# A change to a kernel

A Trainium2 kernel in raw Bass. Each change is traced through the code before it is run; then its result is given, and at the end why.

## The inputs

From the reference program:

~~~python
D_MODEL = 1024
BATCH = 1
SEQ = 256
DEPTH = 2
N_MEM = 256
D_MIX = D_MODEL
CONV_HEADS = 4
CONV_DIM = D_MIX // 4
CONV_WIDTH = 3
REC_HEADS = 4
REC_DIM = D_MIX // 2
REC_HEAD_DIM = REC_DIM // REC_HEADS
REC_EXPAND = 128
REC_FDIM = REC_HEADS * REC_EXPAND
CHUNK = 64
POOL_DIM = D_MIX - CONV_DIM - REC_DIM
POOL_WINDOWS = (2, 4, 8, 16)
POOL_GROUP = POOL_DIM // len(POOL_WINDOWS)
D_IN = 3 * CONV_DIM + 2 * REC_FDIM + 2 * REC_DIM + POOL_DIM
CA_HEADS = 4
CA_HEAD_DIM = D_MODEL // CA_HEADS
D_FF = 2816
ALPHA = (2.0 * DEPTH) ** 0.25
BETA = (8.0 * DEPTH) ** -0.25
LN_EPS = 1e-5
RMS_EPS = 1e-6
GRID_W = 64
CTX_LEN = 256
N_MIXERS = 2
N_HEADS = 8
N_KV_HEADS = 2
HEAD_DIM = D_MODEL // N_HEADS
KV_REP = N_HEADS // N_KV_HEADS
QKV_DIM = (N_HEADS + 2 * N_KV_HEADS) * HEAD_DIM
Q_BLOCK = 128
WINDOW = 128
ROPE_THETA = 10000.0
NEG_INF = -1e30
N_WINDOW_LAYERS = DEPTH // N_MIXERS
PEER_HEADS = 8
PEER_TOPK = 16
N_KEYS = 128
N_EXPERTS = N_KEYS * N_KEYS
PEER_QDIM = 256
def setup_inputs(seed=0):
    out = dict(first_inputs(seed))
    for name, value in second_inputs(seed + 1).items():
        if name != "x":
            out[name + "_2"] = value
    return out
def setup_inputs(seed=0):
    import zlib
    import numpy as np
    out = dict(_drawn_inputs(seed))
    spreads = {}
    factors = {'rec_norm_g': 8.0,
     'pool_scale': 7.025,
     'norm1_gain_2': 8.0,
     'norm2_gain_2': 4.326,
     'q_norm_gain_2': 8.0,
     'k_norm_gain_2': 8.0,
     'attn_sinks_2': 8.0}
    for name, (base, spread) in spreads.items():
        noise = np.random.default_rng([zlib.crc32(name.encode()), seed]).standard_normal(out[name].shape)
        drawn = base * np.exp(spread * noise) if base else spread * noise
        out[name] = __import__('jax').numpy.asarray(drawn.astype(out[name].dtype))
    for name, factor in factors.items():
        out[name] = (out[name] * factor).astype(out[name].dtype)
    return out
~~~

## The kernel

This version passes the check below. Parts that the changes do not touch are left out, as marked.

~~~python
from contextlib import ExitStack, contextmanager
import numpy as np
import concourse.bass as bass
from concourse import mybir
F32 = mybir.dt.float32
BF16 = mybir.dt.bfloat16
U32 = mybir.dt.uint32
U8 = mybir.dt.uint8
ALU = mybir.AluOpType
ACT = mybir.ActivationFunctionType
AX = mybir.AxisListType.X
P = 128
D = 1024
KT = D // P
T = 256
NB = T // P
L = 2
# ... lines 18 to 24 left out
CA_SCALE = 256.0 ** -0.5
HEADS = 8
GROUPS = 2
# ... lines 28 to 32 left out
TOPK = 16
SLOTS = PEER_H * TOPK
LOWEST = -3.0e38
NEG = -1e30
WR = 4
MIX_CHUNKS = 64
ADA_CHUNKS, QKV_CHUNKS, WO_CHUNKS, PQ_CHUNKS = 48, 12, 8, 16
MOD_ROWS = ADA_CHUNKS // WR
CTX_MOD_ROWS = 3
ROW_AT = 0, 1, 2, 4, 3, 5, 6, 7, 8, 9, 10, 11
FIRST_ADA = 12
ROW_TILES = ADA_CHUNKS - FIRST_ADA
# ... lines 45 to 50 stand in the diff
TURN_SLOTS = 2 * GR
FT_SLOTS = TURN_SLOTS // FT_STEP
URGENT_TILES, EARLY_TILES, G2_TILES = 4, 7, 8
ROW_LOADS = (FIRST_ADA - WR + QKV_CHUNKS + WO_CHUNKS + 2 * PQ_CHUNKS) // WR + CTX_MOD_ROWS + 1
# ... lines 55 to 64 left out
LAG = 4
FEW = 8
QUERY_PARTS = (0, 2), (2, 4), (4, 8), (8, 12), (12, 16)
QUERY_BANKS = 0, 1, 0, 1, 0
SCORE_AT = 0, 512, 0, 1024, 1536
LAST_PART = len(QUERY_PARTS) - 1
AHEAD_CHUNKS = QUERY_PARTS[LAST_PART][0]
LAST_QUERIES, PART_SCORES, PART_TAKES = (0, 1, 2, 3), (0, 5), ((0, 1), (5, 6))
ATT_SCORES, ATT_MAX, ATT_OVER = (8, 14, 20, 26), (13, 19, 25, 31), (15, 21, 27, 33)
ATT_PV, ATT_OUT = (19, 25, 31, 37), (23, 29, 35, 41)
# ... lines 75 to 100 left out
Q_SUMS, Q_NORM, Q_TURN, Q_READY = ((SLOTS + s, SLOTS + s + 11) for s in (68, 71, 77, 80))
# ... lines 102 to 119 left out
    at, out = 0, {}
# ... lines 121 to 126 left out
    def __init__(self, eng, refills=()):
        self.eng, self.refills, self.loops, self.count = eng, refills, [], {}
# ... lines 129 to 136 left out
    def skip(self, sem, by):
        self.count[sem.name] = self.count.get(sem.name, self.begin(sem.name)) + by
    def next(self, sem, by=1):
        self.skip(sem, by)
        return self.now(sem)
    def adds(self, sem, by=1):
        self.skip(sem, by)
        return by
# ... lines 145 to 155 left out
def program(nc, a, out):
    with ExitStack() as ctx:
        def sems(names):
            return [ctx.enter_context(nc.semaphore(n)) for n in names.split()]
        (consts_in, window_in, vecs_in, first_in, x_mem_masks_in, ctx_in, subk_in) = sems(
            "consts_in window_in vecs_in first_in x_mem_masks_in ctx_in subk_in")
        (chunk_done, gate_done, up_done, down_done) = sems(
            "chunk_done gate_done up_done down_done")
# ... lines 164 to 182 left out
        (qkv_taken, qk_sq_done, qk_ms_done, qk_std_done, rot_done, rot_taken, roped) = sems(
            "qkv_taken qk_sq_done qk_ms_done qk_std_done rot_done rot_taken roped")
        (s_done, s_max, sink_exp, s_exp, s_prob, pt_done, pt_taken, pv_done, pv_taken, x_added) = sems(
            "s_done s_max sink_exp s_exp s_prob pt_done pt_taken pv_done pv_taken x_added")
# ... lines 187 to 201 left out
        early_in = sems(" ".join(f"early_in_{s}" for s in range(WR)))
# ... lines 203 to 206 left out
        oq_std, oq_taken, oq_roped, new_done = square_done, square_pairs, resid_pairs, mean_done
# ... lines 208 to 211 left out
        def sb(name, cols, dt=F32):
            return ctx.enter_context(nc.sbuf_tensor(name, [P, cols], dt))
        def view(tile, at, *dims):
            n = int(np.prod(dims))
            names = [f"d{i}" for i in range(len(dims))]
            if len(dims) == 1:
                return tile[:, at:at + n]
            return tile[:, at:at + n].rearrange(f"p ({' '.join(names)}) -> p {' '.join(names)}",
                                                **dict(zip(names[1:], dims[1:])))
# ... lines 221 to 227 left out
        rows = view(ring, 0, GR, D)
        fw = view(ring, GR * D, 2, 3, D)
        wring = view(sb("wring", WR * D), 0, WR, D)
        keys_t = view(sb("keys_t", GROUPS * 2 * T), 0, GROUPS, 2 * T)
        vals_tile = sb("vals", 4 * T)
        vals = view(vals_tile, 0, 4, GROUPS * P)
# ... lines 234 to 258 left out
        eps = sb("eps", 2)
# ... lines 260 to 263 left out
        arena = sb("arena", 19044)
# ... lines 265 to 269 left out
        ident, mean_d, rot = const("ident"), const("mean_d"), const("rot")
        cos, sin, restart, iota = const("cos"), const("sin"), const("restart"), const("iota")
        rcount = const("rcount", 2, T)
        ALL, FIRST_BLOCK, LAST_BLOCK = slice(0, T), slice(0, P), slice(P, T)
# ... lines 274 to 305 left out
        h2 = view(arena, 2048, KT, T)
# ... lines 307 to 318 left out
        o_t = view(arena, 11264, HEADS, T)
        pq_t = view(arena, 4096, 16, T)
        pq_b = view(arena, 4096, 16, P)
        probs_b = view(arena, 4096, 2, 2 * T)
        pt_b = view(arena, 5120, 4, 2 * P)
# ... lines 324 to 330 stand in the diff
        rope_tm = [[rope_first[:, 0, :], rope_first[:, 1, :]], [rope_last[:, 0, :], rope_last[:, 1, :]]]
        gain_tm = rope_first[:, 2, :]
# ... lines 333 to 343 stand in the diff
            view(arena, at, D) for at in (14848, 15872, 13824)]
# ... lines 345 to 357 left out
        ps_b = ctx.enter_context(nc.psum_tensor("ps_b", [P, 1024], F32))
        ps_c = ctx.enter_context(nc.psum_tensor("ps_c", [P, 512], F32))
        ps_d = ctx.enter_context(nc.psum_tensor("ps_d", [P, 512], F32))
# ... lines 361 to 380 left out
        NORM_BANK = 3
# ... lines 382 to 392 left out
        def _(eng):
# ... lines 394 to 398 left out
            def chunk_loads(src, at, n, first=0):
                turns = n // WR
                per = {f"weights_{s}": 16 for s in range(WR)}
                if turns > 2:
                    with sp.loop(turns, chunk_done=WR, **per) as i:
                        for s in range(WR):
                            load(s, src[bass.ds(i * WR + (at + s), 1), :, :].rearrange("a p c -> (a p) c"))
                else:
                    for j in range(n):
                        load((first + j) % WR, src[bass.ds(at + j, 1), :, :].rearrange("a p c -> (a p) c"))
# ... lines 409 to 471 left out
            def ring_loads(l, at):
                for i, c in enumerate(RING[l]):
                    load((LAST_WRING + i) % WR, a["second_w"][at + QKV_CHUNKS + c])
                eng.wait_ge(chunk_done, sp.now(chunk_done, -WR))
            def query_loads(l, at, i0, i1):
                for i in range(i0, i1):
                    eng.dma_start(pairs[query_place(l, i)],
# ... lines 479 to 492 stand in the diff
            eng.dma_start(mod_tm[0:2 * ADA_CHUNKS, :], mod_rows.rearrange("c (j t) -> (c j) t", t=P)).then_inc(
                mod_tm_in, 16)
            for i in KEPT_DEAD:
                kept_load(0, FIRST_ADA, i)
# ... lines 497 to 508 left out
            eng.dma_start(window, a["window"]).then_inc(window_in, 16)
            eng.dma_start(rope_last, a["rope"][:, 3:5, :]).then_inc(window_in, 16)
            for i, q_place in enumerate(q_places):
                if i == Q_FREE:
                    eng.wait_ge(dot_done, OWN_FREE + 1)
                    eng.dma_start(rope_first, a["rope"][:, 0:3, :]).then_inc(window_in, 16)
                eng.dma_start(q_place, a["second_w"][LAYER_1 + ADA_CHUNKS + WR + i]).then_inc(q_in, 16)
            at = LAYER_1 + ADA_CHUNKS
            eng.wait_ge(dot_done, N_PAIRS)
            for i in KEPT_EARLY:
                kept_load(1, at, i)
# ... lines 520 to 526 stand in the diff
            for i in range(WR):
                load(i, a["second_w"][at + QKV_CHUNKS + WR + i])
# ... lines 529 to 537 left out
            eng.wait_ge(x_final, sp.next(x_final, KT + (L * NB - 1) * KT))
            eng.dma_start(out[:, :, FIRST_BLOCK], x_t[:, :, FIRST_BLOCK]).then_inc(stored, 16)
# ... lines 540 to 603 left out
        def _(eng):
            pe = Lane(eng)
            mm = nc.tensor.matmul
            def chunk(s):
                eng.wait_ge(weights_in[s], pe.next(weights_in[s], 16))
                return wring[:, s, :]
            def acc_groups(src, cols=ALL, ready=None, at=0, inside=None):
                for j in range(KT):
                    if inside:
                        inside(j)
                    w = chunk((j + at) % WR)
                    for k in range(KT):
                        if ready and j == 0:
                            ready(k)
                        ins = mm(acc_t[:, j, cols], w[:, k * P:(k + 1) * P], src[:, k, cols], start=k == 0,
                                 stop=k == KT - 1)
                    ins.then_inc(chunk_done, pe.adds(chunk_done))
            def fm_group(c, bank, src, act_ready=None, between=None):
                for t in range(2):
                    if t and between:
                        between()
                    w = chunk((c + t) % WR)
                    for k in range(KT):
                        if t == 0 and act_ready:
                            act_ready(k)
                        ins = mm(bank[:, t * T:(t + 1) * T], w[:, k * P:(k + 1) * P], src[:, k, :],
                                 start=k == 0, stop=k == KT - 1)
                    ins.then_inc(chunk_done, pe.adds(chunk_done))
            def tm_group(c, bank, src):
                w = [chunk((c + t) % WR) for t in range(2)]
                for b in range(NB):
                    for k in range(KT):
                        ins = mm(bank[:, b * T:(b + 1) * T], src[:, k, b * P:(b + 1) * P],
                                 w[k // 4][:, (k % 4) * T:(k % 4 + 1) * T], start=k == 0, stop=k == KT - 1)
                        if b == NB - 1 and k in (3, 7):
                            ins.then_inc(chunk_done, pe.adds(chunk_done))
# ... lines 640 to 684 left out
            def mod_row_free():
                if pe.now(mod_row_taken):
                    eng.wait_ge(mod_row_taken, pe.now(mod_row_taken))
# ... lines 688 to 694 left out
            def qk_stats(n, g, rope):
                eng.wait_ge(qk_sq_done, pe.next(qk_sq_done))
                if n:
                    eng.wait_ge(qk_std_done, pe.next(qk_std_done))
                mm(ps_a[:, D:D + 512], mean_d, view(arena, 9216 + 512 * g, 512), start=True, stop=True).then_inc(
                    qk_ms_done, pe.adds(qk_ms_done))
                eng.wait_ge(qkv_taken, pe.next(qkv_taken))
                if rope:
                    if n:
                        eng.wait_ge(rot_taken, pe.next(rot_taken))
                    mm(ps_a[:, D + 512:2 * D], rot, raw_at[g], start=True, stop=True).then_inc(
                        rot_done, pe.adds(rot_done))
# ... lines 707 to 721 left out
            def own_stats(to_ms, to_rot):
                eng.wait_ge(qk_sq_done, pe.next(qk_sq_done))
                mm(to_ms, mean_d, std_k, start=True, stop=True).then_inc(qk_ms_done, pe.adds(qk_ms_done))
                eng.wait_ge(qkv_taken, pe.next(qkv_taken))
                mm(to_rot, rot, raw_k, start=True, stop=True).then_inc(rot_done, pe.adds(rot_done))
                pe.skip(qk_std_done, 1)
            def own_query(half, k, to, cols):
                if half == 0 and k == 0:
                    eng.wait_ge(q_in, Q_LANDED + 16 * len(q_places))
                ins = mm(to, h2[:, k, cols], q_places[4 * half + k // 2][:, k % 2 * 512:(k % 2 + 1) * 512],
# ... lines 732 to 741 stand in the diff
                    eng.wait_ge(oq_taken, pe.next(oq_taken, 2))
                else:
                    eng.wait_ge(s_exp, pe.next(s_exp))
                if h % 2 == 0:
                    eng.wait_ge(pt_taken, pe.next(pt_taken))
# ... lines 747 to 767 left out
            def joined_attention():
# ... lines 769 to 805 left out
                for a in range(2):
# ... lines 807 to 811 left out
                    own_query(0, 6 + a, ps_d[:, :], LAST_BLOCK)
            def joined_ready(k):
                if k % 4 == 0:
                    eng.wait_ge(pv_taken, pe.next(pv_taken))
# ... lines 816 to 821 stand in the diff
                fm_group(0, ps_b[:, 0:512], h2, mod_ready)
                mod_row_free()
                tm_group(2, ps_b[:, 512:1024], h2)
                qk_stats(0, 4, rope)
# ... lines 826 to 841 stand in the diff
                    eng.wait_ge(pt_taken, pe.next(pt_taken, 2))
                for r in range(2):
# ... lines 844 to 854 left out
            def half_weights(h, probs_h):
                eng.wait_ge(s_prob, pe.next(s_prob))
                for j in range(4):
                    for r in range(2):
                        at = j % 2 * T + r * P
                        ins = nc.tensor.transpose((ps_c, ps_d)[j // 2][:, at:at + P], probs_h[:, r, j * P:(j + 1) * P],
# ... lines 861 to 890 stand in the diff
                eng.wait_ge(roped, pe.next(roped, 5))
# ... lines 892 to 1046 left out
            def weighted_sums(l):
                def ctx_piece(n):
# ... lines 1049 to 1096 left out
                    if n in Q_TURN:
                        half = Q_TURN.index(n)
                        if half == 0:
                            eng.wait_ge(roped, pe.next(roped, 2))
# ... lines 1101 to 1107 left out
                def second_block(n):
                    if n in LAST_QUERIES:
                        last_query(l, LAST_QUERIES.index(n))
                    if n in PART_SCORES:
                        part_scores(l, LAST_PART - 1 + PART_SCORES.index(n))
# ... lines 1113 to 1119 stand in the diff
                        half_scores(1, ATT_SCORES.index(n), l == 1)
                    if l == 1 and n == LAST_TURN:
                        query_turn(1, 1, ps_d[:, :])
# ... lines 1123 to 1128 left out
                    if n == B1_MEAN:
                        mean_of(sq_b, ps_c[:, LAST_BLOCK], mean_d, sq2_done, 4).then_inc(ms2_done, pe.adds(ms2_done))
# ... lines 1131 to 1141 left out
                    if n in B1_SCORES:
                        half = B1_SCORES.index(n)
# ... lines 1144 to 1198 left out
            eng.sem_inc(chunk_done, AHEAD["chunk_done"])
# ... lines 1200 to 1419 left out
            for l in range(L):
                if l == 0:
                    eng.wait_ge(std_done, 4 * L)
# ... lines 1423 to 1431 stand in the diff
                first_scores(l)
                weighted_sums(l)
        @block.scalar
        def _(eng):
            ac = Lane(eng)
            def act(out, in_, func, **k):
                return nc.scalar.activation(out, in_, func, **k)
            def squares(src, ready=None, cols=ALL):
                for j in range(4):
                    if ready is not None:
                        eng.wait_ge(ready, ac.next(ready, 2))
                    act(
                        sq2[:, 2 * j:2 * j + 2, cols], src[:, 2 * j:2 * j + 2, cols], ACT.Square).then_inc(
# ... lines 1445 to 1448 left out
            def modulate(l, part, who, cols=ALL):
                for k in range(KT):
                    if k % 2 == 0:
                        eng.wait_ge(norm2_done, ac.next(norm2_done))
                    act(h2[:, k, cols], h2[:, k, cols], ACT.Identity, scale=gains[:, l, part, k, who:who + 1],
                                            bias=mods[:, l, 24 * part + k, who:who + 1]).then_inc(
# ... lines 1455 to 1459 left out
            def mod_row_take(i, bank, row):
# ... lines 1461 to 1470 left out
                scale = float(D) if bank == 2 else 1.0
# ... lines 1472 to 1476 left out
            def qk_take(l, g, of_ctx=False):
                bank = ps_b[:, (g % 2) * 512:(g % 2 + 1) * 512]
                gain = second[:, sc_["q_gain" if g < 4 else "k_gain"][0] + l:][:, 0:1]
                if of_ctx:
                    eng.wait_ge(early_part_done, ac.next(early_part_done))
                else:
                    eng.wait_ge(chunk_done, ac.next(chunk_done, 2))
                act(view(arena, 9216 + 512 * g, 512), bank, ACT.Square).then_inc(qk_sq_done, ac.adds(qk_sq_done))
                act(raw_at[g], bank, ACT.Copy, scale=gain).then_inc(qkv_taken, ac.adds(qkv_taken))
            def values_take(first_block, of_ctx=False):
                if of_ctx:
                    eng.wait_ge(early_part_done, ac.next(early_part_done))
                else:
                    eng.wait_ge(chunk_done, ac.next(chunk_done, 2))
                act(view(vals_tile, first_block * T, 512), ps_b[:, 512:1024], ACT.Copy).then_inc(
                    qkv_taken, ac.adds(qkv_taken))
            def qk_deviation(g):
# ... lines 1494 to 1506 stand in the diff
                base = 24 + 12 * (h % 2)
                eng.wait_ge(s_max, ac.next(s_max))
                if l == 1:
                    act(stats[:, base + 8:base + 10], stats[:, base + 6:base + 8], ACT.Exp).then_inc(
                        sink_exp, ac.adds(sink_exp))
                for r in range(2):
                    ins = act(probs_h[:, r, :], ps_a[:, at + 512 * r:at + 512 * (r + 1)], ACT.Exp, scale=SCALE,
                              bias=stats[:, base + 2 + r:base + 3 + r], accum_out=stats[:, base + 4 + r:base + 5 + r])
                ins.then_inc(s_exp, ac.adds(s_exp))
            def own_key_take(l):
                gain = second[:, sc_["k_gain"][0] + l:][:, 0:1]
                act(std_k, view(ps_b, 0, 2, P), ACT.Square).then_inc(qk_sq_done, ac.adds(qk_sq_done))
                act(raw_k, view(ps_b, 0, 2, P), ACT.Copy, scale=gain).then_inc(qkv_taken, ac.adds(qkv_taken))
            def own_value_take(j):
                act(vals[:, j, :], ps_b[:, 512:512 + T], ACT.Copy).then_inc(qkv_taken, ac.adds(qkv_taken))
            def own_deviation(ms):
                eng.wait_ge(qk_ms_done, ac.next(qk_ms_done))
# ... lines 1524 to 1536 stand in the diff
                    pt_taken, ac.adds(pt_taken))
            def joined_attention(l):
# ... lines 1539 to 1543 left out
                for a in range(2):
                    eng.wait_ge(s_max, ac.next(s_max))
                    for h in range(4 * a, 4 * a + 4):
                        act(new_probs[:, h, :], ps_a[:, D + h * P:D + (h + 1) * P], ACT.Exp, scale=SCALE,
                            bias=new_neg[:, h:h + 1], accum_out=new_sum[:, h:h + 1])
# ... lines 1549 to 1555 left out
                for a in range(2):
                    eng.wait_ge(pt_done, ac.next(pt_done))
                    act(o_t[:, 4 * a:4 * a + 4, FIRST_BLOCK], view(ps_a, D + 512 * a, 4, P), ACT.Copy).then_inc(
                        pv_taken, ac.adds(pv_taken))
                query_sums(0, ps_d[:, :])
                query_ready(0, ps_b[:, 512:D], LAST_BLOCK)
            def half_weights(pt_h):
                for i in range(2):
# ... lines 1564 to 1586 stand in the diff
                    eng.wait_ge(s_max, ac.next(s_max))
                    if sink:
                        act(stats[:, 16:20], stats[:, 12:16], ACT.Exp).then_inc(sink_exp, ac.adds(sink_exp))
                    for r in range(REP):
                        ins = act(probs[u % 2][:, r, 0:n], ps_a[:, r * 512:r * 512 + n], ACT.Exp, scale=SCALE,
                                  bias=stats[:, 4 + r:5 + r], accum_out=stats[:, 8 + r:9 + r])
                    ins.then_inc(s_exp, ac.adds(s_exp))
                exps(0)
                for u in range(units):
# ... lines 1596 to 1598 left out
                    for j in blocks:
                        eng.wait_ge(pt_done, ac.next(pt_done))
                        act(pt[:, j, :], (ps_c, ps_d)[j % 2][:, :], ACT.Copy).then_inc(pt_taken, ac.adds(pt_taken))
# ... lines 1602 to 1669 left out
            def weighted_sums(l):
                def second_block(n):
                    if n in ATT_PV:
# ... lines 1673 to 1679 stand in the diff
                        query_ready(1, ps_d[:, :], LAST_BLOCK)
                    if n == B1_ADD:
                        ac.skip(chunk_done, RING_WO)
                        ac.skip(kept_used, len(KEPT_WO))
                        for j in range(4):
                            eng.wait_ge(x_added, ac.next(x_added, 2))
                            act(sq_b[:, 2 * j:2 * j + 2, :], x_t[:, 2 * j:2 * j + 2, LAST_BLOCK], ACT.Square).then_inc(
# ... lines 1687 to 1699 left out
                    if n - LAG in B1_SCORES:
                        half = B1_SCORES.index(n - LAG)
# ... lines 1702 to 1872 left out
                def exps(i):
                    eng.wait_ge(decay_done, ac.next(decay_done))
                    act(dec[i % 2], dec[i % 2], ACT.Exp).then_inc(exp_done, ac.adds(exp_done))
# ... lines 1876 to 1944 left out
            for l in range(L):
# ... lines 1946 to 1950 left out
                else:
# ... lines 1952 to 1958 stand in the diff
                first_scores(l)
                weighted_sums(l)
        @block.vector
        def _(eng):
            ve = Lane(eng, ("down_done",))
            V = nc.vector
            def bcast(ap, *shape):
                return ap.to_broadcast([P, *shape])
# ... lines 1967 to 1971 left out
            def gain(l, part):
# ... lines 1973 to 2001 left out
            def qk_norm(g, rope, key_at, tiles=0, inside=None):
# ... lines 2003 to 2022 left out
                V.tensor_tensor(out, raw, r, ALU.mult).then_inc(roped, ve.adds(roped))
            def own_rope(cols, rotated):
# ... lines 2025 to 2029 left out
                V.tensor_tensor(raw_k, raw_k, bcast(cos[:, cols].unsqueeze(1), 2, P), ALU.mult).then_inc(
                    dve_step, ve.adds(dve_step))
                V.tensor_tensor(out, rotated, bcast(sin[:, cols].unsqueeze(1), 2, P), ALU.mult).then_inc(
                    dve_step, ve.adds(dve_step))
                eng.wait_ge(dve_step, ve.now(dve_step))
                V.tensor_tensor(raw_k, raw_k, out, ALU.add).then_inc(dve_step, ve.adds(dve_step))
                eng.wait_ge(dve_step, ve.now(dve_step))
# ... lines 2037 to 2053 stand in the diff
                    V.reciprocal(scale, scale).then_inc(dve_step, ve.adds(dve_step))
                    eng.wait_ge(dve_step, ve.now(dve_step))
                    V.tensor_tensor(q, view(raw, 0, 4, P), bcast(scale.unsqueeze(2), 4, P), ALU.mult).then_inc(
                        oq_taken, ve.adds(oq_taken))
# ... lines 2058 to 2072 stand in the diff
                V.tensor_reduce(top, view(ps_b, 0, 2, 512)[:, :, 0:3 * P], AX, ALU.max).then_inc(
                    dve_step, ve.adds(dve_step))
# ... lines 2075 to 2078 left out
                V.tensor_scalar(own_neg[:, 2 * h:2 * h + 2], top, -1.0, None, ALU.mult).then_inc(s_max, ve.adds(s_max))
# ... lines 2080 to 2132 left out
            def half_over(l, h, probs_h):
                base = 24 + 12 * (h % 2)
                sums, over = stats[:, base + 4:base + 6], stats[:, base + 10:base + 12]
                if l == 1:
                    eng.wait_ge(sink_exp, ve.next(sink_exp))
                eng.wait_ge(s_exp, ve.next(s_exp))
                if l == 1:
                    V.tensor_tensor(sums, sums, stats[:, base + 8:base + 10], ALU.add).then_inc(
                        dve_step, ve.adds(dve_step))
                    eng.wait_ge(dve_step, ve.now(dve_step))
                V.reciprocal(over, sums).then_inc(dve_step, ve.adds(dve_step))
                eng.wait_ge(dve_step, ve.now(dve_step))
                V.tensor_tensor(probs_h, probs_h, bcast(over.unsqueeze(2), 2, 2 * T), ALU.mult).then_inc(
                    s_prob, ve.adds(s_prob))
                ve.skip(pt_done, 2)
# ... lines 2148 to 2422 left out
            def weighted_sums(l):
# ... lines 2424 to 2447 left out
                def slots(n0, n1):
                    for n in range(n0, n1):
# ... lines 2450 to 2453 left out
                        if l == 0 and n == X_NORM:
                            eng.wait_ge(early_part_done, 3)
# ... lines 2456 to 2462 stand in the diff
                        if l == 0 and n in OWN_MAX:
                            own_max(OWN_MAX.index(n))
# ... lines 2465 to 2870 left out
                V.tensor_tensor(sq2[:, k, :], x_t[:, k, :], x_t[:, k, :], ALU.mult).then_inc(
                    sq2_done, ve.adds(sq2_done))
# ... lines 2873 to 2889 stand in the diff
                    joined_attention()
                project_out(x_t, l, 0, 0, FIRST_BLOCK)
                eng.wait_ge(x_added, ve.now(x_added))
                rms(x_t, FIRST_BLOCK)
# ... lines 2894 to 2914 left out
    half = P // 2
# ... lines 2916 to 2922 left out
    rope = np.stack([(c["cos"], c["sin"] * turn)[i % 2].T.reshape(NB, P, P)[i // 2] for i in range(4)], 1)
# ... lines 2924 to 2934 left out
def laid_out(x):
# ... lines 2936 to 2941 left out
    def ada_chunks(w):
        return w.reshape(4, 2, P, -1, 512).transpose(3, 0, 2, 1, 4).reshape(-1, P, D)
    def row_chunks(w):
        return w.T.reshape(-1, P, D)
    def act(v):
        return v.T.reshape(KT, P, T).transpose(1, 0, 2)
    ffn, mixw, secw = [], [], []
    for l in range(L):
# ... lines 2950 to 2957 left out
        if l == 0:
            secw.append(ada_chunks(x["ada_w_2"][0][:, :FIRST_ADA * P]))
        else:
# ... lines 2961 to 2966 stand in the diff
        for g in range(4):
# ... lines 2968 to 2973 left out
    rows = lambda v: np.broadcast_to(v.reshape(1, -1), (P, v.size))
    parts = dict(ada_b=fm(x["ada_b_2"]), gain1=fm(x["norm1_gain_2"]), gain2=fm(x["norm2_gain_2"]),
# ... lines 2976 to 2982 stand in the diff
                mix_w=np.concatenate(mixw), second_w=np.concatenate(secw),
                ada_rows=row_chunks(x["ada_w_2"][0][:, FIRST_ADA * P:]),
                c_rows=np.broadcast_to(np.stack([x["c_2"][0], x["c_ctx_2"]]), (P, 2, D)),
# ... lines 2986 to 3001 left out
~~~

## The check

Each version is built for the chip and then run in the instruction-level simulator with its race detector on. The run must end, and the outputs must be finite and agree with the reference within bounds. A version can fail by a data race, a semaphore race, a deadlock, NaN or inf, wrong values, a read of memory that it has not written, or a refusal by the build. The simulator fills memory that was never written with NaN and refuses most reads of bytes that still belong to an earlier tile. The race detector takes semaphore waits and drains, with what follows from them, as order. Queue order serves between TensorE's matmuls and transposes, except in the row-tile case below; on another engine it does not order a compute instruction's write after an earlier compute instruction's read, whatever the distance. It also counts as data races, when nothing orders them, two engines on one PSUM bank and 32-partition quadrant, reads included; two matmuls from different row tiles of one tiling mode into one bank and quadrant; and two Pool instructions in which different Q7 cores both read or both write the same 16 partitions, the cores being counted from each operand's start partition. A wait on an engine's compute instruction covers its earlier compute instructions. Most reads of SBUF or PSUM bytes last written under another tensor's name are refused, padding included.

## Change 1, to the kernel above

~~~diff
--- before.py
+++ after.py
@@ -45,6 +45,7 @@
 SECOND_CHUNKS = QKV_CHUNKS + WO_CHUNKS + PQ_CHUNKS
 PQ_AT = QKV_CHUNKS + WO_CHUNKS
 LAYER_1 = FIRST_ADA + SECOND_CHUNKS
+FIRST_Q = LAYER_1 + ADA_CHUNKS + SECOND_CHUNKS
 GR = 8
 FT_STEP = 4
 FT_TURNS = (FT - 2) // FT_STEP
@@ -324,7 +325,7 @@
         o_b = qk_n[:, :, FIRST_BLOCK]
         probs_c = [view(arena, 1024 * i, 2, 2 * T) for i in range(2)]
         pt_c = [view(arena, 13312 + 1024 * i, 4, 2 * P) for i in range(2)]
-        HALF_AT = 0, 0, 0, D
+        HALF_AT = 0, D, 0, D
         sq_b = view(arena, 4096, KT, P)
         raw_k, std_k = view(arena, 8192, 2, P), view(arena, 11264, 2, P)
         rope_first, rope_last = view(arena, 10240, 3, P), view(mem_tile, 512, 2, P)
@@ -333,11 +334,17 @@
         q_tm = [[view(arena, 0, 4, P), view(arena, 512, 4, P)], [view(arena, 1536, 4, P)] * 2]
         q_turned = view(arena, 1024, 4, P)
         q_unread = view(arena, 5120, 4, P)
+        rope_in, ROPE_LANDED = early_in[3], 32
+        rope_x0 = view(arena, 9984, 6, P)
+        rope_tm0, gain_tm0 = [[rope_x0[:, 3 * b, :], rope_x0[:, 3 * b + 1, :]] for b in range(NB)], rope_x0[:, 5, :]
+        q_tm0 = [[view(arena, 4096 + 1024 * b + 512 * half, 4, P) for half in range(2)] for b in range(NB)]
+        q_turned0, q_unread0 = view(arena, 8704, 4, P), view(arena, 10752, 4, P)
         own_probs = [view(arena, at, 2, 3 * P) for at in (12800, 0)]
         own_pt = [view(arena, at, 2, 3, P) for at in (8704, 9472)]
         o_part = view(arena, 4096, HEADS, P)
         new_probs, new_pt = view(arena, 0, HEADS, P), view(arena, 1024, HEADS, P)
         own_neg, own_sum, q_scale, own_sink = (lbs[:, 8 * i:8 * i + 8] for i in range(4))
+        q_scale0 = [q_scale, own_neg]
         new_top, new_neg, new_sum, new_keep, new_over = (stats[:, 24 + 8 * i:32 + 8 * i] for i in range(5))
         q_places = [mem_tile[:, 3 * T:3 * T + D], consts[:, cc["rcount"][0]:cc["rcount"][0] + D], vec_tile[:, :]] + [
             ctx_t.rearrange("p k t -> p (k t)")[:, i * D:(i + 1) * D] for i in range(2)] + [
@@ -479,14 +486,15 @@
                                   a["second_w"][at + PQ_AT + 2 * i:at + PQ_AT + 2 * i + 2].rearrange(
                                       "a p c -> p a c")).then_inc(query_in[i], 16)
             mod_row_loads(MOD_ROWS - 1)
-            chunk_loads(a["second_w"], FIRST_ADA, 2 * WR)
+            chunk_loads(a["second_w"], FIRST_ADA, WR)
+            chunk_loads(a["second_w"], FIRST_Q, WR)
             for done in ff_done:
                 eng.wait_ge(done, AHEAD[done.name] + L * 2 * FT)
             eng.wait_ge(row_used, GR + 4 * SLOTS)
-            for i in range(0, AHEAD_CHUNKS // 2, 2):
-                query_loads(0, FIRST_ADA, i, i + 2)
-                if i < QKV_CHUNKS - 2 * WR:
-                    chunk_loads(a["second_w"], FIRST_ADA + 2 * WR + i, 2, i)
+            eng.dma_start(rope_x0, a["rope"]).then_inc(rope_in, 16)
+            for i, at in enumerate((WR, 0, WR)):
+                query_loads(0, FIRST_ADA, 2 * i, 2 * i + 2)
+                chunk_loads(a["second_w"], FIRST_Q + at, WR)
             chunk_loads(a["second_w"], FIRST_ADA + QKV_CHUNKS, WR)
             for out_done in mod_row_out:
                 eng.wait_ge(out_done, 16 * MOD_ROWS // 2)
@@ -520,7 +528,7 @@
             eng.wait_ge(pair_used, N_PAIRS)
             query_loads(1, at, 0, AHEAD_CHUNKS // 2)
             chunk_loads(a["second_w"], at + QKV_CHUNKS, WR)
-            eng.wait_ge(roped, 2 * (HEADS // 2 + 1) + 3)
+            eng.wait_ge(roped, HEADS // 2 + 2 + 3)
             kept_load(1, at, ROT_PLACE)
             eng.wait_ge(s_done, NEW_SCORES)
             last_load(at, 0)
@@ -732,10 +740,10 @@
                          start=k == 0, stop=k == KT - 1)
                 if k == KT - 1:
                     ins.then_inc(oq_done, pe.adds(oq_done))
-            def query_turn(b, half, to):
+            def query_turn(b, half, to, q=q_tm):
                 eng.wait_ge(oq_roped, pe.next(oq_roped))
                 for i in range(4):
-                    ins = nc.tensor.transpose(to[:, i * P:(i + 1) * P], q_tm[b][half][:, i, :], ident)
+                    ins = nc.tensor.transpose(to[:, i * P:(i + 1) * P], q[b][half][:, i, :], ident)
                 ins.then_inc(pt_done, pe.adds(pt_done))
             def own_scores(h):
                 if h == 0:
@@ -816,6 +824,18 @@
             def turn_inside(j):
                 if j == 6:
                     query_turn(1, 0, ps_b[:, 512:D])
+            def last_turn_inside(j):
+                if j == 3:
+                    query_turn(1, 1, ps_c[:, :], q_tm0)
+            def first_query(b, half, k0, k1):
+                bank = ps_b[:, 512:D] if (b, half) == (0, 1) else ps_b[:, 0:512]
+                for k in range(k0, k1):
+                    if k % 2 == 0:
+                        chunk(k // 2)
+                    ins = mm(bank, h2[:, k, b * P:(b + 1) * P], wring[:, k // 2, k % 2 * 512:(k % 2 + 1) * 512],
+                             start=k == 0, stop=k == KT - 1)
+                    if k % 2:
+                        ins.then_inc(chunk_done, pe.adds(chunk_done))
             def qkv(rope):
                 def between(g):
                     return lambda: qk_stats(g, g - 1, rope)
@@ -826,16 +846,15 @@
                 for g in range(4):
                     if g == 1:
                         eng.wait_ge(qkv_taken, pe.next(qkv_taken))
-                    if rope and g == 3:
-                        half_scores(0, 0, False)
                     fm_group(2 * g, ps_b[:, (g % 2) * 512:(g % 2 + 1) * 512], h2, None, between(g) if g else None)
             def half_scores(b, h, windowed):
                 g, base = h // 2, D if b else HALF_AT[h]
-                if b == 0:
-                    eng.wait_ge(roped, pe.next(roped, 1 if h else 2))
-                if h and (b or h < 3):
+                if b == 0 and h == 0:
+                    eng.wait_ge(pt_taken, pe.next(pt_taken))
+                    eng.wait_ge(roped, pe.next(roped))
+                if h and (b or h >= 2):
                     eng.wait_ge(s_exp, pe.next(s_exp))
-                if b == 0 and h == 3:
+                if b == 0 and h == 1:
                     eng.wait_ge(qk_std_done, pe.next(qk_std_done))
                     eng.wait_ge(rot_taken, pe.next(rot_taken))
                 if windowed and h == 0:
@@ -861,30 +880,48 @@
                                                   ident)
                     if j % 2:
                         ins.then_inc(pt_done, pe.adds(pt_done))
-            def half_values(h, pt_h, bank):
+            def half_values(h, pt_h, at, places=2):
                 g = h // 2
                 eng.wait_ge(pt_taken, pe.next(pt_taken, 2))
-                if h >= 2:
+                if h >= places:
                     eng.wait_ge(pv_taken, pe.next(pv_taken))
                 for j in range(4):
-                    ins = mm(ps_b[:, bank * 512:bank * 512 + T], vals[:, j, g * P:(g + 1) * P], pt_h[:, j, :],
+                    ins = mm(ps_b[:, at:at + T], vals[:, j, g * P:(g + 1) * P], pt_h[:, j, :],
                              start=j == 0, stop=j == 3)
                 ins.then_inc(pv_done, pe.adds(pv_done))
             def block_attention():
+                fm_group(0, ps_b[:, 0:512], h2, mod_ready)
+                mod_row_free()
+                tm_group(2, ps_b[:, 512:D], h2)
+                qk_stats(0, 4, True)
+                first_query(0, 0, 0, KT)
+                eng.wait_ge(qkv_taken, pe.next(qkv_taken))
+                first_query(0, 1, 0, KT)
+                query_turn(0, 0, ps_c[:, :], q_tm0)
+                eng.wait_ge(oq_taken, pe.next(oq_taken))
+                first_query(1, 0, 0, 2)
+                half_scores(0, 0, False)
                 half_scores(0, 1, False)
-                qk_stats(4, 3, True)
+                first_query(1, 0, 2, KT)
+                query_turn(0, 1, ps_d[:, :], q_tm0)
+                eng.wait_ge(pt_taken, pe.next(pt_taken))
                 half_weights(0, probs_c[0])
-                half_values(0, pt_c[0], 1)
                 half_scores(0, 2, False)
+                eng.wait_ge(oq_taken, pe.next(oq_taken))
+                half_values(0, pt_c[0], 512, 1)
                 half_weights(1, probs_c[1])
                 half_scores(0, 3, False)
-                half_values(1, pt_c[1], 0)
+                half_values(1, pt_c[1], 512, 1)
+                query_turn(1, 0, ps_c[:, :], q_tm0)
+                eng.wait_ge(oq_taken, pe.next(oq_taken))
+                first_query(1, 1, 0, KT)
+                eng.wait_ge(pt_taken, pe.next(pt_taken))
                 for h in range(2, 4):
                     half_weights(h, probs_c[h % 2])
-                    half_values(h, pt_c[h % 2], (h + 1) % 2)
+                    half_values(h, pt_c[h % 2], 512, 1)
                 eng.wait_ge(s_exp, pe.next(s_exp, 2))
             def heads_ready(k):
-                if k == 0 or k == 6:
+                if k == 6:
                     eng.wait_ge(pv_taken, pe.next(pv_taken))
             def attention(blocks, windowed, units=NB * GROUPS):
                 n = len(blocks) * P
@@ -1113,7 +1150,7 @@
                     if n in ATT_OVER:
                         half_weights(ATT_OVER.index(n), probs_b)
                     if n in ATT_PV:
-                        half_values(ATT_PV.index(n), pt_b, ATT_PV.index(n) % 2)
+                        half_values(ATT_PV.index(n), pt_b, ATT_PV.index(n) % 2 * 512)
                     if n in ATT_SCORES:
                         if n == ATT_SCORES[0]:
                             eng.wait_ge(sc_taken, pe.next(sc_taken, 2))
@@ -1423,9 +1460,10 @@
                     mod_row_part(NORM_BANK, 0, 1)
                     mean_of(sq2, ps_c[:, 0:T], mean_d, sq2_done, KT).then_inc(ms2_done, pe.adds(ms2_done))
                     mod_row_part(NORM_BANK, 1, WR)
-                    qkv(1)
                     block_attention()
-                    acc_groups(o_t, FIRST_BLOCK, heads_ready)
+                    acc_groups(o_t, FIRST_BLOCK, heads_ready, 0, last_turn_inside)
+                    pe.skip(oq_taken, 1)
+                    eng.wait_ge(pt_taken, pe.next(pt_taken))
                 else:
                     joined_attention()
                     acc_groups(o_t, FIRST_BLOCK, joined_ready, 0, turn_inside)
@@ -1494,13 +1532,11 @@
                 eng.wait_ge(qk_ms_done, ac.next(qk_ms_done))
                 act(view(arena, 9216 + 512 * g, 512), ps_a[:, D:D + 512], ACT.Sqrt, scale=D / P,
                     bias=eps[:, 1:2]).then_inc(qk_std_done, ac.adds(qk_std_done))
-            def qkv(l, first_block, attending=False):
+            def qkv(l, first_block):
                 qk_take(l, 4)
                 values_take(first_block)
                 qk_deviation(4)
                 for g in range(4):
-                    if g == 3 and attending:
-                        half_exps(l, 0, 0, probs_c[0])
                     qk_take(l, g)
                     qk_deviation(g)
             def half_exps(l, h, at, probs_h):
@@ -1524,13 +1560,17 @@
                 act(std_k, ms, ACT.Sqrt, scale=D / P, bias=eps[:, 1:2]).then_inc(qk_std_done, ac.adds(qk_std_done))
             def query_sums(half, raw):
                 eng.wait_ge(oq_done, ac.next(oq_done))
+                square_sums(raw, q_unread, q_scale[:, 4 * half:4 * half + 4])
+            def square_sums(raw, unread, sums):
                 for i in range(4):
-                    ins = act(q_unread[:, i, :], raw[:, i * P:(i + 1) * P], ACT.Square,
-                              accum_out=q_scale[:, 4 * half + i:4 * half + i + 1])
+                    ins = act(unread[:, i, :], raw[:, i * P:(i + 1) * P], ACT.Square, accum_out=sums[:, i:i + 1])
                 ins.then_inc(oq_std, ac.adds(oq_std))
                 eng.wait_ge(oq_std, ac.now(oq_std))
-                some = q_scale[:, 4 * half:4 * half + 4]
-                act(some, some, ACT.Sqrt, scale=1.0 / P, bias=eps[:, 1:2]).then_inc(oq_std, ac.adds(oq_std))
+                act(sums, sums, ACT.Sqrt, scale=1.0 / P, bias=eps[:, 1:2]).then_inc(oq_std, ac.adds(oq_std))
+            def first_query(b, half):
+                eng.wait_ge(chunk_done, ac.next(chunk_done, WR))
+                square_sums(ps_b[:, 512:D] if (b, half) == (0, 1) else ps_b[:, 0:512], q_unread0,
+                            q_scale0[b][:, 4 * half:4 * half + 4])
             def query_ready(half, src, cols):
                 eng.wait_ge(pt_done, ac.next(pt_done))
                 act(qk_n[:, 4 * half:4 * half + 4, cols], src.rearrange("p (j t) -> p j t", t=P), ACT.Copy).then_inc(
@@ -1564,23 +1604,37 @@
                     eng.wait_ge(pt_done, ac.next(pt_done))
                     act(pt_h[:, 2 * i:2 * i + 2, :], (ps_c, ps_d)[i][:, :].rearrange("p (j t) -> p j t", t=T),
                         ACT.Copy).then_inc(pt_taken, ac.adds(pt_taken))
-            def half_values(o_h, bank):
+            def half_values(o_h, at):
                 eng.wait_ge(pv_done, ac.next(pv_done))
-                act(o_h, ps_b[:, bank * 512:bank * 512 + T].rearrange("p (r t) -> p r t", t=P),
+                act(o_h, ps_b[:, at:at + T].rearrange("p (r t) -> p r t", t=P),
                     ACT.Copy).then_inc(pv_taken, ac.adds(pv_taken))
             def block_attention(l):
                 def out(h):
-                    half_values(o_t[:, 2 * h:2 * h + 2, FIRST_BLOCK], (h + 1) % 2)
-                half_exps(l, 1, HALF_AT[1], probs_c[1])
+                    half_values(o_t[:, 2 * h:2 * h + 2, FIRST_BLOCK], 512)
+                def exps(h):
+                    half_exps(l, h, HALF_AT[h], probs_c[h % 2])
+                qk_take(l, 4)
+                values_take(2)
+                qk_deviation(4)
+                first_query(0, 0)
+                first_query(0, 1)
+                query_ready(0, ps_c[:, :], FIRST_BLOCK)
+                exps(0)
+                query_ready(1, ps_d[:, :], FIRST_BLOCK)
+                exps(1)
                 half_weights(pt_c[0])
+                first_query(1, 0)
                 out(0)
-                half_exps(l, 2, HALF_AT[2], probs_c[0])
+                exps(2)
                 half_weights(pt_c[1])
-                half_exps(l, 3, HALF_AT[3], probs_c[1])
+                exps(3)
                 out(1)
+                query_ready(0, ps_c[:, :], LAST_BLOCK)
+                first_query(1, 1)
                 for h in range(2, 4):
                     half_weights(pt_c[h % 2])
                     out(h)
+                query_ready(1, ps_c[:, :], LAST_BLOCK)
             def attention(blocks, sink, units=NB * GROUPS):
                 n = len(blocks) * P
                 def exps(u):
@@ -1673,7 +1727,7 @@
                         half_weights(pt_b)
                     if n in ATT_OUT:
                         h = ATT_OUT.index(n)
-                        half_values(o_b[:, 2 * h:2 * h + 2, :], h % 2)
+                        half_values(o_b[:, 2 * h:2 * h + 2, :], h % 2 * 512)
                     if n in ATT_MAX:
                         half_exps(l, ATT_MAX.index(n), D, probs_b)
                     if l == 1 and n == LAST_READY:
@@ -1952,7 +2006,6 @@
                     ac.skip(x_final, KT)
                     rms(x_t, l, 0, 0, x_final, LAST_BLOCK)
                 if l == 0:
-                    qkv(l, 2, True)
                     block_attention(l)
                 else:
                     joined_attention(l)
@@ -2037,17 +2090,21 @@
                 V.tensor_tensor(out, raw_k, std_k, ALU.mult).then_inc(roped, ve.adds(roped))
             def swapped(t):
                 return [t.rearrange("p (a c d) -> p a c d", a=2, c=2)[:, :, c, :] for c in range(2)]
-            def rope_tables():
-                eng.wait_ge(window_in, 48)
+            def rope_tables(tables, gain):
                 for b in range(NB):
-                    V.tensor_tensor(rope_tm[b][0], rope_tm[b][0], gain_tm, ALU.mult).then_inc(
+                    V.tensor_tensor(tables[b][0], tables[b][0], gain, ALU.mult).then_inc(
                         dve_step, ve.adds(dve_step))
                     for c in range(2):
-                        V.tensor_tensor(swapped(rope_tm[b][1])[c], swapped(rope_tm[b][1])[c], swapped(gain_tm)[1 - c],
+                        V.tensor_tensor(swapped(tables[b][1])[c], swapped(tables[b][1])[c], swapped(gain)[1 - c],
                                         ALU.mult).then_inc(dve_step, ve.adds(dve_step))
                 eng.wait_ge(dve_step, ve.now(dve_step))
             def query_norm(b, half, raw, step):
-                q, scale = q_tm[b][half], q_scale[:, 4 * half:4 * half + 4]
+                query_step(q_tm[b][half], q_turned, rope_tm[b], q_scale[:, 4 * half:4 * half + 4], raw, step)
+            def first_query(b, half):
+                raw = ps_b[:, 512:D] if (b, half) == (0, 1) else ps_b[:, 0:512]
+                for step in range(4):
+                    query_step(q_tm0[b][half], q_turned0, rope_tm0[b], q_scale0[b][:, 4 * half:4 * half + 4], raw, step)
+            def query_step(q, turned, tables, scale, raw, step):
                 eng.wait_ge(dve_step, ve.now(dve_step))
                 if step == 0:
                     eng.wait_ge(oq_std, ve.next(oq_std, 2))
@@ -2058,15 +2115,15 @@
                 elif step == 1:
                     eng.wait_ge(oq_taken, ve.now(oq_taken))
                     for c in range(2):
-                        to, of = (t.rearrange("p h (a c d) -> p h a c d", a=2, c=2) for t in (q_turned, q))
+                        to, of = (t.rearrange("p h (a c d) -> p h a c d", a=2, c=2) for t in (turned, q))
                         V.tensor_tensor(to[:, :, :, c, :], of[:, :, :, 1 - c, :],
-                                        bcast(swapped(rope_tm[b][1])[c].unsqueeze(1), 4, 2, P // 4),
+                                        bcast(swapped(tables[1])[c].unsqueeze(1), 4, 2, P // 4),
                                         ALU.mult).then_inc(dve_step, ve.adds(dve_step))
                 elif step == 2:
-                    V.tensor_tensor(q, q, bcast(rope_tm[b][0].unsqueeze(1), 4, P), ALU.mult).then_inc(
+                    V.tensor_tensor(q, q, bcast(tables[0].unsqueeze(1), 4, P), ALU.mult).then_inc(
                         dve_step, ve.adds(dve_step))
                 else:
-                    V.tensor_tensor(q, q, q_turned, ALU.add).then_inc(oq_roped, ve.adds(oq_roped))
+                    V.tensor_tensor(q, q, turned, ALU.add).then_inc(oq_roped, ve.adds(oq_roped))
             def own_max(h):
                 top, sink = stats[:, 24 + 2 * (h % 2):26 + 2 * (h % 2)], second[:, sc_["sinks"][0] + 2 * h:][:, 0:2]
                 eng.wait_ge(s_done, ve.next(s_done))
@@ -2456,7 +2513,8 @@
                             rms(x_t, FIRST_BLOCK)
                         if l == 0 and n == X_ROPE:
                             own_rope(FIRST_BLOCK, view(ps_d, 0, 2, P))
-                            rope_tables()
+                            eng.wait_ge(window_in, 48)
+                            rope_tables(rope_tm, gain_tm)
                         for half in range(2 if l == 0 else 0):
                             if 0 <= n - Q_NORM[half] < 4:
                                 query_norm(0, half, ps_b[:, half * 512:(half + 1) * 512], n - Q_NORM[half])
@@ -2873,17 +2931,22 @@
             for l in range(L):
                 rms(x_t, LAST_BLOCK if l else ALL)
                 if l == 0:
-                    ve.skip(chunk_done, WR + QKV_CHUNKS)
-                    for g in (4, 0, 1):
-                        qk_norm(g, True, T)
-                    half_max(l, 0, HALF_AT[0])
-                    qk_norm(2, True, T, 0, lambda: half_over(l, 0, probs_c[0]))
-                    half_max(l, 1, HALF_AT[1])
-                    qk_norm(3, True, T, 0, lambda: half_over(l, 1, probs_c[1]))
-                    half_max(l, 2, HALF_AT[2])
-                    half_max(l, 3, HALF_AT[3])
-                    half_over(l, 2, probs_c[0])
-                    half_over(l, 3, probs_c[1])
+                    ve.skip(chunk_done, 2 * WR + 2 * KT)
+                    eng.wait_ge(rope_in, ROPE_LANDED)
+                    rope_tables(rope_tm0, gain_tm0)
+                    qk_norm(4, True, T)
+                    first_query(0, 0)
+                    first_query(0, 1)
+                    for h in range(2):
+                        half_max(l, h, HALF_AT[h])
+                    for h in range(2):
+                        half_over(l, h, probs_c[h])
+                    first_query(1, 0)
+                    for h in range(2, 4):
+                        half_max(l, h, HALF_AT[h])
+                    for h in range(2, 4):
+                        half_over(l, h, probs_c[h % 2])
+                    first_query(1, 1)
                 else:
                     ve.skip(chunk_done, WR)
                     own_rope(LAST_BLOCK, view(ps_a, 512, 2, P))
@@ -2961,6 +3024,7 @@
             secw.append(ada_chunks(x["ada_w_2"][l]))
         secw += [fm_chunks(x["w_qkv_2"][l][:, 1024:1280]), tm_chunks(x["w_qkv_2"][l][:, 1280:]),
                  (ada_chunks if l else fm_chunks)(x["w_qkv_2"][l][:, :1024]), fm_chunks(x["w_o_2"][l]), fm_chunks(x["peer_w_q_2"][l])]
+    secw.append(ada_chunks(x["w_qkv_2"][0][:, :1024]))
     vecs1 = []
     for l in range(L):
         blocks = np.zeros((P, 2, P), np.float32)
@@ -2976,7 +3040,8 @@
                  q_gain=x["q_norm_gain_2"].T, k_gain=x["k_norm_gain_2"].T, sinks=rows(x["attn_sinks_2"][0]),
                  c=np.stack([fm(x["c_2"][0]), fm(x["c_ctx_2"])], 2))
     consts, masks, window, rope = shape_constants()
-    rope = np.stack([rope[:, 0], rope[:, 1], rows(x["q_norm_gain_2"][1]), rope[:, 2], rope[:, 3]], 1).astype(np.float32)
+    gain = [rows(x["q_norm_gain_2"][l]) for l in range(L)]
+    rope = np.stack([rope[:, 0], rope[:, 1], gain[1], rope[:, 2], rope[:, 3], gain[0]], 1).astype(np.float32)
     return dict(rope=rope, consts=consts, masks=masks, window=window, vecs1=np.concatenate(vecs1, 1),
                 vecs2=np.concatenate([parts[n].reshape(P, -1) for n in SECOND], 1),
                 x_t=act(x["x"][0]), mem_t=act(x["mem"][0]), ctx_t=act(x["ctx_2"][0]), ffn=np.concatenate(ffn),
~~~

### Trace

1. Hunks in order.
- `FIRST_Q` indexes eight new chunks in `second_w`.
- `HALF_AT` becomes 0, D, 0, D.
- New views: `rope_x0` 9984–10752, `q_tm0` 4096–6144, `q_turned0` 8704–9216, `q_unread0` 10752–11264, `q_scale0` in `lbs`; `rope_in` reuses `early_in[3]`.
- SP loads the query chunks twice, loads `rope_x0`, and waits for a new `roped` value.
- PE gets `first_query`, reordered `half_scores` and `block_attention`, `half_values` at column 512, and a turn inside `acc_groups`.
- ACT and DVE follow with `square_sums`, `query_step` and new orders.
- The host adds `ada_chunks` of the query weights and a sixth rope row.

2. Chunk indices. Layer 0 occupies 12+12+8+16 = 48 chunks and layer 1 occupies 48+36 = 84, so `FIRST_Q` = 48+48+36 = 132. The new append is last, so it lands at 132–139. `ada_chunks` makes chunk j of half n hold contraction blocks 2j and 2j+1, 512 columns each. PE reads `wring[:, k // 2, k % 2 * 512:...]`, which matches. SP loads half 0, then halves 1, 0, 1 from `enumerate((WR, 0, WR))`. PE runs (0,0), (0,1), (1,0), (1,1), the same order. `query_loads` still covers 0–6 in twos.

3. Count of `chunk_done`. K and V add 4 and four queries add 4 each, so 20. ACT takes 2+2+4·4 = 20. DVE skips 2·4+2·8 = 24, which is 4 for the earlier part and 20 here; the old 4+12 = 16 had the same form. The total grows by 8, so the ring phase modulo 4 is unchanged.

4. Rope data. The host stack is cos0, sin0, gain1, cos1, sin1, gain0. `rope_first` (0:3) and `rope_last` (3:5) still get their old rows; `rope_tm0` uses 3b and 3b+1, and `gain_tm0` row 5. Does 32 mean landed? The Trainium skill's DMA page says only the full 16 means all data landed, so 32 needs exactly one earlier load on `early_in[3]`. `early_in` has `WR` = 4 slots, which gives slot 3 one load if each is loaded once; the loading lines are left out. DVE waits `ROPE_LANDED` before `rope_tables`.

5. Can the DMA into 9984–10752 meet an earlier user? SP first loads `FIRST_Q` into slots that K and V held, so K and V have been multiplied from a finished `h2`. The layer's norm is therefore behind. The K squares sit at 11264, above it. Other arena users are in omitted lines.

6. Bank `ps_b[:, 0:512]`. K is read by `qk_take`; PE passes `qkv_taken` in `qk_stats` before `first_query(0, 0)`. Block 1 overwrites it after `oq_taken` 1, and (1,1) after `oq_taken` 3. DVE's step 0 raises `oq_taken` after waiting `oq_std` by 2, so ACT's squares also precede. The PSUM page makes a same-bank overlap of two engines an error; these waits exclude it.

7. Bank `ps_b[:, 512:D]`. Values are read before PE's second `qkv_taken`, then `first_query(0, 1)` writes. `half_values(0)` follows `oq_taken` 2. `half_values(1)`, (2), (3) wait `pv_taken` 1, 2, 3, and `heads_ready` waits the fourth at k = 6. Heads 0–5 are covered by the first three, so removing the k = 0 wait loses nothing.

8. Score banks. `half_scores(0, 0)` uses banks 0 and 1 after the query copy and `roped`. `half_scores(0, 1)` uses banks 2 and 3 after `qk_std_done` and `rot_taken`, the two readers of the K statistics. Halves 2 and 3 wait `s_exp` 1 and 2, which cover the exponentials; the maxima precede them through `s_max`. The final `s_exp` by 2 reaches 4 before `acc_groups`.

9. Transpose banks. `pt_done` on PE: turn 1, turn 2, weights 3–4, 5–6, turn 7, weights 8–9, 10–11, turn 12. ACT takes them as 1, 2, 3–4, 5–6, 7, 8–9, 10–11, 12. `pt_taken` on PE: 1+1+2+2+1+2+2+1 = 12, matching ACT. Each reuse of `ps_c` or `ps_d` follows a wait for its copy.

10. Is there a cycle? ACT's `exps(0)` needs `half_max(0)`, which sits after DVE's two first queries; those need ACT's earlier squares. `exps(1)` comes after the second copy, which needs PE's turn of (0,1); PE gets there after both score halves, and neither needs `exps(1)`. DVE's `first_query(1, 0)` needs ACT's squares, placed before `exps(2)`, whose maximum follows on DVE. `last_turn_inside` needs DVE's last query, which needs nothing from `acc_groups`. No cycle.

11. DVE's scratch. `q_turned0` is rewritten after the previous query's step 3 read it. Step 1 waits for `oq_taken` from the newer step 0; that wait covers earlier DVE instructions, so the write is ordered. The skill's VectorE page warns that same-engine reads after writes need a semaphore; each step opens on `dve_step`, and step 1 on `oq_taken`. Steps 2 and 3 write `q` after `dve_step` waits.

12. ACT's scratch. `q_unread0` is rewritten after `oq_std` waits. `q_scale0` gives each block its own eight columns, and halves use 4·half, so nothing is overwritten before its reciprocal.

13. The SP wait on `roped`. Layer 0 now adds one instead of five: 13−4 = 9, and `HEADS // 2 + 2 + 3` is 9. `s_done` stays at four here, so `NEW_SCORES` holds.

14. DVE's count of `pt_done`. `half_over` does `ve.skip(pt_done, 2)`, 8 in all, while PE now adds 12, and no added DVE line skips the four turns. Does DVE wait on `pt_done` later? No printed DVE line does; `query_step`, whose turns already existed for layer 1, skips nothing either. The DVE attention helpers are left out, so this stays open: a later relative wait would be four short and could race.

15. Later loads. `KEPT_DEAD` loads follow the WO chunk loads and may run while DVE finishes (1,1). Their destinations are left out. `q_tm0`'s later neighbours, `sq_b` and `pt_b` among them, come after PE's twelfth `pt_taken`.

16. Values. Squares are summed per head, root taken with scale 1/P and `eps[:, 1:2]`, then gain and rotation through the same tables as layer 1. `half` selects four heads, and score halves 0 and 1 need only the first four. Values agree.

17. Weighing. No certain fault appears in printed lines. The riskiest new access is the reuse of `ps_b[:, 0:512]` by block 1, closed by `eng.wait_ge(oq_taken, pe.next(oq_taken))`. The main remaining risk is a data race from an uncounted `pt_done` or an overlap with an omitted view. The forecast is a pass.

Verdict before the run: it passes the check (chance of passing: 62 in 100).

### Result

The version passed the check. It also gave the right result on a Trainium2 chip.

## Why change 1 passed

A near version failed with a data race:

~~~text
PsumBankConflict: PSUM bank conflict (core 0): Activation READ(ps_d) and the earlier PE WRITE(ps_d) both use PSUM bank 7, partitions 0-31, and nothing orders them: the earlier instruction is PE instruction #4243 and engine Activation is only synchronized with PE instructions through #4235.
Prior Instruction I-7134 :  PE Matmult out=[dt.float32@ps_d_set+384:[[512, 128], [1, 128]]] in=[dt.float32@consts_set:[[1936, 128], [1, 128]], dt.float32@arena_set+896:[[19044, 128], [1, 128]]] start_tensor_calc=True stop_tensor_calc=True is_transpose=True tile_size=(128, 128) tile_position=(0, 0)  update:S[pt_done]++1
[cut]
~~~

From that version to this one (the hunks that bear on the fault; 4 others are left out):

~~~diff
--- before.py
+++ after.py
@@ -850,7 +850,6 @@
             def half_scores(b, h, windowed):
                 g, base = h // 2, D if b else HALF_AT[h]
-                if b == 0 and h % 2 == 0:
+                if b == 0 and h == 0:
                     eng.wait_ge(pt_taken, pe.next(pt_taken))
-                if b == 0 and h == 0:
                     eng.wait_ge(roped, pe.next(roped))
                 if h and (b or h >= 2):
@@ -906,11 +905,12 @@
                 first_query(1, 0, 2, KT)
                 query_turn(0, 1, ps_d[:, :], q_tm0)
+                eng.wait_ge(pt_taken, pe.next(pt_taken))
                 half_weights(0, probs_c[0])
                 half_scores(0, 2, False)
                 eng.wait_ge(oq_taken, pe.next(oq_taken))
-                half_values(0, pt_c[0], 512)
+                half_values(0, pt_c[0], 512, 1)
                 half_weights(1, probs_c[1])
                 half_scores(0, 3, False)
-                half_values(1, pt_c[1], 512 + T)
+                half_values(1, pt_c[1], 512, 1)
                 query_turn(1, 0, ps_c[:, :], q_tm0)
                 eng.wait_ge(oq_taken, pe.next(oq_taken))
~~~

The easiest break is bank reuse of `ps_d` in PE's `block_attention`. `query_turn(0, 1, ps_d[:, :], q_tm0)` fills it, ACT's `query_ready(1, ps_d[:, :], FIRST_BLOCK)` copies it out, and `half_weights(0, probs_c[0])` refills it. The added `eng.wait_ge(pt_taken, pe.next(pt_taken))` between them makes PE wait for that copy.

The near version lacked the line there. It took the second `pt_taken` in `half_scores(0, 2)`, under `h % 2 == 0`, after `half_weights(0)`. The message's write reads arena+896 and lands at ps_d+384: `probs_c[0][:, 1, 384:512]`, the last of the eight transposes, #4243. Eight earlier is #4235, the last transpose of `query_turn(0, 1)`, so the unnamed ACT read is very likely that `query_ready`. The wait on `s_prob` in `half_weights` does not help: it leads back to `exps(0)`, which ACT issues before this copy.

The rule is in the message and the PSUM page: two engines on one bank and quadrant must be ordered, reads included. The near version also put half 1 at `512 + T`, in the bank from which ACT copies half 0; the passing version uses one place and waits on `pv_taken` from half 1. The near version's own condition for that wait is not printed. In the printed ACT order `out(0)` precedes the `half_weights(pt_c[1])` copies whose `pt_taken` `half_values(1)` awaits, so that pair is ordered there without `pv_taken`, and no run reports it.

The trace in hindsight. The forecast was right. Step 9 decides it: its `pt_taken` count of 1+1+2+2+1+2+2+1 = 12 includes the separate wait for the second turn, and "Each reuse of `ps_c` or `ps_d` follows a wait for its copy" holds. It does not quote that wait, nor ask whether `s_prob` would have served; step 17 names `ps_b` as riskiest instead. Step 7 closes the other bank change with real counts. Step 16's "the same tables as layer 1" is wrong as worded: layer 0 uses its own `rope_tm0`, built with its own gain by the same code. Steps 4, 5, 14 and 15 rest on left-out lines: the early loads, arena users, DVE's `pt_done` and later destinations. The simulator pass and the right chip result show no fault from those doubts in those runs.

To carry over. When a PSUM bank gains a new user in a reordered pipeline, find, before each refill by TensorE, the wait that covers the previous copy out. A wait on a later stage's semaphore counts only if its producer comes after that copy.
